# A change to a kernel

A Trainium2 kernel in raw Bass. Each change is traced through the code before it is run; then its result is given, and at the end why.

## The inputs

From the reference program:

~~~python
D_MODEL = 1024
BATCH = 1
SEQ = 256
DEPTH = 2
GRID_W = 64
CTX_LEN = 256
NORM_EPS = 1e-6
ROPE_BASE = 10000.0
DEEPNORM_ALPHA = (2.0 * DEPTH) ** 0.25
DEEPNORM_BETA = (8.0 * DEPTH) ** -0.25
MLA_HEADS = 8
MLA_Q_LORA = 256
MLA_KV_LORA = 128
MLA_NOPE = 64
MLA_ROPE = 32
MLA_V = 64
MLA_SCALE = (MLA_NOPE + MLA_ROPE) ** -0.5
DN_HEADS = 8
DN_HEAD_DIM = 64
DN_WIDTH = DN_HEADS * DN_HEAD_DIM
DN_CONV = 5
DN_CHUNK = 64
GQA_HEADS = 8
GQA_KV_HEADS = 2
GQA_GROUP = GQA_HEADS // GQA_KV_HEADS
GQA_HEAD_DIM = 64
GQA_SCALE = GQA_HEAD_DIM ** -0.5
WINDOW = 128
Q_BLOCK = 128
N_EXPERTS = 64
TOP_K = 8
N_GROUPS = 8
TOPK_GROUPS = 4
EXPERT_DIM = 256
SHARED_DIM = 256
ROUTED_SCALE = 2.5
EXPERT_BLOCK = 128
IN_SIZES = (MLA_Q_LORA, MLA_KV_LORA, MLA_ROPE,
            3 * DN_WIDTH, 2 * DN_HEADS, 2 * DN_HEADS, DN_WIDTH,
            GQA_HEADS * GQA_HEAD_DIM, GQA_KV_HEADS * GQA_HEAD_DIM, GQA_KV_HEADS * GQA_HEAD_DIM,
            3 * D_MODEL)
D_IN = sum(IN_SIZES)
~~~

The reference program's inputs, by name, type and shape:

~~~text
x: float32 [1, 256, 1024]
c: float32 [1, 1024]
ctx: float32 [1, 256, 1024]
c_ctx: float32 [1024]
w_ada: float32 [2, 1024, 6144]
b_ada: float32 [2, 6144]
w_in: float32 [2, 1024, 6336]
mla_q_norm: float32 [2, 256]
mla_kv_norm: float32 [2, 128]
w_uq: float32 [2, 256, 768]
w_ukv: float32 [2, 128, 1024]
dn_conv: float32 [2, 5, 1536]
dn_a_log: float32 [2, 2, 8]
dn_dt_bias: float32 [2, 2, 8]
dn_norm: float32 [2, 64]
gqa_sink: float32 [2, 8]
w_o_mla: float32 [2, 512, 1024]
w_o_dn: float32 [2, 512, 1024]
w_o_gqa: float32 [2, 512, 1024]
w_out: float32 [2, 1024, 1024]
ln1_g: float32 [2, 1024]
ln1_b: float32 [2, 1024]
w_router: float32 [2, 1024, 64]
router_bias: float32 [2, 64]
w_exp_gate: float32 [2, 64, 1024, 256]
w_exp_up: float32 [2, 64, 1024, 256]
w_exp_down: float32 [2, 64, 256, 1024]
w_sh_gate: float32 [2, 1024, 256]
w_sh_up: float32 [2, 1024, 256]
w_sh_down: float32 [2, 256, 1024]
ln2_g: float32 [2, 1024]
ln2_b: float32 [2, 1024]
~~~

## The kernel

This version passes the check below. Parts that the changes do not touch are left out, as marked.

~~~python
from contextlib import ExitStack
import numpy as np
import concourse.bass as bass
from concourse import mybir
F32 = mybir.dt.float32
I32 = mybir.dt.int32
ALU = mybir.AluOpType
ACT = mybir.ActivationFunctionType
AX = mybir.AxisListType
P = 128
D = 1024
KT = D // P
DEPTH = 2
SEG = 256
T = 2 * SEG
NT = T // P
# ... lines 17 to 30 left out
NE, TOPK, NG, TOPG = 64, 8, 8, 4
FE = 256
ROUTED_SCALE = 2.5
CAP = 64
SLOTS = 4
TURNS = (32, 17)
NBASE = TURNS[0] * 2 + 2
UNIT = 32
UNITS = ((4, 2, 4, 2), (2, 2, 4, 2, 1, 4, 1, 1))
ENTRY = 4 * UNIT
FIXED = 4
RANK_A = (2, 3, 0, 4, 5, 1, 6, 7)
RANK_B = (-2, -3, -1, -4, -4, -1, -4, -4)
FIXED_RANK = 256
AFTER_A = 1 << 17
FAR = 1 << 14
MASKED = -1e30
C_DQKV, C_AB, C_GATES = 416, 1952, 3264
ZCH = [(0, 0, 416), (1952, 416, 512), (2464, 928, 512), (2976, 1440, 288)]
ZW = 1728
# ... lines 51 to 57 stand in the diff
    parts = {}
    parts["ident"] = np.eye(P)
    parts["tri0"] = same & (i[:, None] <= i[None, :])
    parts["blk"] = same
# ... lines 62 to 76 left out
    for name, dim in (("m", ROPE), ("g", HD)):
# ... lines 78 to 82 left out
        for f, nm in ((np.cos, "cos"), (np.sin, "sin")):
            tab = f(ang.astype(np.float32)).reshape(2, P, 2 * n).transpose(1, 0, 2)
            parts[nm + name] = tab.reshape(P, 4 * n)
    parts["before"] = i[:, None] < i[None, :]
    parts["ones"] = np.ones((P, P))
    g = np.arange(NG)
# ... lines 89 to 95 stand in the diff
    blocks = blocks_of_turn(1)
    entry = 2 * i[:, None] + np.arange(2)[None, :]
    parts["lista"] = np.array(RANK_A)[entry % 8]
    parts["listb"] = np.array(RANK_B)[entry % 8] + entry // 8
    parts["listkeep"] = entry >= FIXED
    parts["listfix"] = np.where(entry < FIXED, entry, 0)
    parts["blka"] = np.tile(np.array([[ENTRY * RANK_A[j] for j, _, _ in blocks]]), (P, 1))
    parts["blkb"] = np.tile(np.array([[ENTRY * RANK_B[j] + UNIT * u for j, u, _ in blocks]]), (P, 1))
    parts["blkfix"] = np.tile(np.array([[ENTRY * (FIXED_RANK + j) + UNIT * u for j, u, _ in blocks if j < FIXED]]), (P, 1))
    parts["placefix"] = np.tile(ENTRY * (FIXED_RANK + np.arange(FIXED)[None, :]) + 1, (P, 1))
    rows = np.array([UNIT * UNITS[1][e] if e < FIXED else 0 for e in range(NE)])
    parts["rowsfix"] = np.tile(rows[None, :] - 1, (P, 1))
# ... lines 108 to 112 left out
    return np.concatenate([np.asarray(v, np.float32) for v in parts.values()], 1), at
# ... lines 114 to 117 left out
        self.eng, self.sem, self.n = eng, sem, 0
    def add(self, ins):
        ins.then_inc(self.sem, 1)
        self.n += 1
    def sync(self):
        self.eng.wait_ge(self.sem, self.n)
    def run(self, ins):
        self.add(ins)
        self.sync()
def trunk(nc, a, out, depth=DEPTH):
    with ExitStack() as ctx:
# ... lines 129 to 132 left out
        def sem(name):
            if name not in taken:
                taken[name] = shared[len(taken)]
            return taken[name]
# ... lines 137 to 139 left out
        UT = sb("UT", [P, KT, T])
# ... lines 141 to 146 left out
        EXPERT = sb("EXPERT", [1, 2 * P], I32)
        NPAIR = sb("NPAIR", [1, 1], I32)
        IXG = sb("IXG", [P, 10], I32)
        IXV = sb("IXV", [P, 10], I32)
        IXS = sb("IXS", [P, 2], I32)
        BEI = sb("BEI", [P, 2], I32)
        PS = ctx.enter_context(nc.psum_tensor("PS", [P, 8, 512], F32))
# ... lines 154 to 156 left out
        blk_d = nc.dram_tensor("blk_d", [2 * P, 1], I32).ap()
        def cst(name):
            o, n = CAT[name]
            return CB[:, o:o + n]
        ident = cst("ident")
        def ar(off, *dims):
            n = int(np.prod(dims))
            v = AR[:, off:off + n]
            if len(dims) == 1:
                return v
            names = "abcde"[:len(dims)]
            return v.rearrange(f"p ({' '.join(names)}) -> p {' '.join(names)}", **{c: k for c, k in zip(names[1:], dims[1:])})
# ... lines 169 to 231 left out
        SHARED_DOWN = CB[:, P:P + 2 * D].rearrange("p (k n) -> p k n", k=2)
# ... lines 233 to 240 left out
        MOE = ("oh", "ixp", "ixd", "tr", "xt", "gu", "sg", "h", "ht", "hte", "y", "ye")
        moe_dma = [{k: [own_sem(f"s_moe{l}_{k}{q}") for q in range(2)] for k in ("xg", "sc")} for l in range(depth)]
        moe = {}
        later = {}
# ... lines 245 to 283 left out
        KEPT_UNITS = 3
# ... lines 285 to 301 left out
        def stage_start():
            s_c, s_ct, s_cs, s_b, s_ps, s_ev, s_rt, s_mt, s_tp, s_te, s_ted = (
# ... lines 304 to 376 left out
        OT = [ar(ZW * NT, 4, T), ar(ZW * NT + 2048, 4, T), ar(ZW * NT + 4096, 4, T)]
        O_MLA, O_GQA, _ = OT
# ... lines 379 to 383 left out
        def stage_z(l, t0):
            s_ps, s_ea, s_ed = (sem(f"s_z_{x}") for x in ("ps", "ea", "ed"))
            s_g, s_ms, s_rt, s_cn, s_tp, s_te, s_pj, s_pe_, s_rq, s_hp, s_he = (
# ... lines 387 to 503 left out
            def pe(e):
# ... lines 505 to 520 left out
                def turned_latents():
                    for t in range(NT):
# ... lines 523 to 525 left out
                        for k in range(3):
                            if k == 2 or t >= t0:
                                col = Z_CQ + k * P
# ... lines 529 to 604 left out
            s_sc, s_mx, s_ex, s_es, s_p, s_t, s_pt, s_pv, s_o = (sem(nm + x) for x in ("sc", "mx", "ex", "es", "p", "t", "pt", "pv", "o"))
# ... lines 606 to 780 left out
        def half(c):
            return slice(64 * c, 64 * c + 64)
# ... lines 783 to 1058 left out
        def stage_dn_scan(l, t0):
# ... lines 1060 to 1083 left out
            TT = spare(1024, 2, 2, 4, CH)
# ... lines 1085 to 1290 left out
            def act(e, ch):
# ... lines 1292 to 1308 left out
                def other_half(s, v):
                    for g in range(2):
# ... lines 1311 to 1316 left out
                        W = W0 if v == 1 else TT
# ... lines 1318 to 1351 left out
            def dve(e, ch):
# ... lines 1353 to 1401 left out
                def state(s, k):
                    step = 2 * s + k
# ... lines 1404 to 1410 left out
                def output(s, k):
                    if s in outs:
                        step = 2 * (s - outs[0]) + k
# ... lines 1414 to 1531 left out
        def stage_merge(l, t0):
            nm = f"s_mg_"
            s_gp, s_sg, s_op, s_tm, s_mt, s_ld, s_yp, s_ye, s_var, s_std, s_nx, s_next, s_t1, s_u, s_tp, s_te, s_up = (
                sem(nm + x) for x in ("gp", "sg", "op", "tm", "mt", "ld", "yp", "ye", "var", "std", "nx", "next", "t1", "u", "tp", "te", "up"))
# ... lines 1536 to 1549 left out
            up = ar(B0 + 4096 + 8192, 2, D)
# ... lines 1551 to 1555 left out
            made, more = divmod(KEPT_UNITS, nt // 2)
# ... lines 1557 to 1566 left out
                            mat, o = (cst("ident"), o_tile(t, c)) if which == 0 else (cst("rev"), o_tile(BACK[t], 1 - c))
# ... lines 1568 to 1694 left out
            def tail_over(e):
# ... lines 1696 to 1772 left out
            def pool(e, ch):
# ... lines 1774 to 1779 left out
                for i in range(nt):
# ... lines 1781 to 1783 left out
                    e.tensor_copy(up[:, i % 2, :].rearrange("p (k q) -> p k q", k=KT), u[:, i % 2, :].rearrange("p (q k) -> p k q", k=KT)).then_inc(s_up, 1)
            return dict(act=act, pe=pe, dve=dve, pool=pool, sp=sp)
        FS = ar(0, NT, D)
        R0 = 4096
        DEST = ar(R0, NT, NE)
# ... lines 1789 to 1795 stand in the diff
            s_b, s_lg, s_lc, s_lt, s_sc, s_m, s_ct, s_bi, s_be, s_gp, s_sg, s_h, s_hp, s_he, s_yp, s_ye, s_wk, s_placed = (
                sem(nm + x) for x in ("b", "lg", "lc", "lt", "sc", "m", "ct", "bi", "be", "gp", "sg", "h", "hp", "he", "yp", "ye", "wk", "placed"))
            tiles = range(t0, NT)
            nt = len(tiles)
            Q0 = M0 + 2048
            SC, SEL, MK, EQ, CUM, TMP = (ar(Q0 + 256 * i, NT, NE) for i in (0, 1, 2, 4, 5, 7))
            W, RM, TW = (ar(M0 + 7500 + 256 * i, NT, NE) for i in range(3))
            PR = ar(Q0 + 2048, NT, NG, NG)
# ... lines 1804 to 1808 left out
            CNT, NBK, CB_, T64 = (ar(Q0 + 2880 + 64 * i, NE) for i in range(4))
# ... lines 1810 to 1816 left out
            HTs = ar(Q0 + 4224, 2, 2, P)
# ... lines 1818 to 1821 left out
            be, over, v1, v2, CATOT = (sm(268 + i, 1) for i in range(5))
            NA, CA = (ar(Q0 + 4736 + 64 * i, NE) for i in range(2))
            PLA, PLB = (ar(Q0 + 4864 + 80 * i, NBASE) for i in range(2))
            def tb(v, n):
                return v.rearrange("p (o n) -> p o n", o=1).broadcast_to([P, nt, n])
            later["bias", l] = lambda e: e.dma_start(BIAS, a["router_bias"][l:l + 1, :].broadcast_to([P, NE])).then_inc(s_b, 16)
            def act(e, ch):
                e.wait_ge(s_lt, 1)
                e.activation(SC[:, t0:NT].rearrange("p (h c) n -> p h c n", h=2), PS[:, 0, 256:256 + nh].rearrange("p (c h n) -> p h c n", h=2, n=NE), ACT.Sigmoid).then_inc(s_sc, 1)
                def gated(i):
                    e.wait_ge(s_gp, i + 1)
                    if i >= 2:
                        e.wait_ge(s_h, i - 1)
                    e.activation(SGs[:, i % 2], PS[:, 4 + i % 2, 0:FE], ACT.Silu)
                    e.activation(UPs[:, i % 2], PS[:, 4 + i % 2, FE:2 * FE], ACT.Copy).then_inc(s_sg, 1)
                gated(0)
                for i in range(nt):
                    if i + 1 < nt:
                        gated(i + 1)
                    e.wait_ge(s_hp, i + 1)
                    e.activation(HTs[:, i % 2], PS[:, 2, 0:256].rearrange("p (k q) -> p k q", k=2), ACT.Copy).then_inc(s_he, 1)
                    for c in range(2):
                        e.wait_ge(s_yp, 2 * i + c + 1)
                        e.activation(FS[:, t0 + i, c * 512:(c + 1) * 512], PS[:, 3 - 2 * c, :], ACT.Copy).then_inc(s_ye, 1)
                    if t0 and i == nt - 1:
                        e.wait_ge(s_bi, 1)
                        e.dma_start(blk_d.rearrange("(p c) o -> p (c o)", c=2), BEI[:, :]).then_inc(s_be, 16)
                        e.wait_ge(s_be, 16)
                        e.dma_start(EXPERT[:, :], blk_d.rearrange("p o -> o p")).then_inc(s_be, 16)
            def sp_after(e):
                if t0 == 0:
                    e.wait_ge(s_bi, 1)
                    e.dma_start(blk_d.rearrange("(p c) o -> p (c o)", c=2), BEI[:, :]).then_inc(s_be, 16)
                    e.wait_ge(s_be, 16)
                    e.dma_start(EXPERT[:, :], blk_d.rearrange("p o -> o p")).then_inc(s_be, 16)
# ... lines 1857 to 1862 stand in the diff
                        e.wait_ge(s_hp, i - 1)
                    e.tensor_tensor(HS[:, i % 2], SGs[:, i % 2], UPs[:, i % 2], ALU.mult).then_inc(s_h, 1)
                moe[l]["first_gathers"](e)
            last = l == DEPTH - 1
            wg, wu = (SHARED_GATE, SHARED_UP) if last else (slot(("shgu", l), half * KT * FE, KT, FE) for half in range(2))
            def gate_up(e, i, halves):
                t = t0 + i
                if i >= 2:
                    e.wait_ge(s_sg, i - 1)
                for half in halves:
                    for k in range(KT):
                        m = e.matmul(PS[:, 4 + i % 2, half * FE:(half + 1) * FE], UT[:, k, t * P:(t + 1) * P], (wg, wu)[half][:, k, :], start=k == 0, stop=k == KT - 1)
                if halves[-1]:
                    m.then_inc(s_gp, 1)
            def first_gate_up(e):
                if last:
                    for i in range(1, 3):
                        e.wait_ge(s_shared[i], 16)
                else:
                    landed(e, ("shgu", l))
                gate_up(e, 0, range(2))
            later["first_gate_up", l] = first_gate_up
            def pe(e):
                def counts():
                    e.wait_ge(s_m, 1)
                    for t in tiles:
                        for t2 in range(t0, t + 1):
                            m = e.matmul(PS[:, 6, t * NE:(t + 1) * NE], cst("ones" if t2 < t else "before"), MK[:, t2, :], start=t2 == t0, stop=t2 == t)
                    for t in tiles:
                        m = e.matmul(PS[:, 6, 256:256 + NE], cst("ones"), MK[:, t, :], start=t == t0, stop=t == NT - 1)
                    m.then_inc(s_ct, 1)
                def turned_inputs(i):
                    e.wait_ge(s_h, i + 1)
                    if i >= 1:
                        e.wait_ge(s_he, i)
                    for k in range(2):
                        m = e.transpose(PS[:, 2, k * P:(k + 1) * P], HS[:, i % 2, k * P:(k + 1) * P], ident)
                    m.then_inc(s_hp, 1)
                def out(i, c):
                    e.wait_ge(s_he, i + 1)
                    if i >= 1:
                        e.wait_ge(s_ye, 2 * i + c - 1)
                    for k in range(2):
                        m = e.matmul(PS[:, 3 - 2 * c, :], HTs[:, i % 2, k, :], wd[:, k, c * 512:(c + 1) * 512], start=k == 0, stop=k == 1)
                    m.then_inc(s_yp, 1)
                first_rows = moe[l]["first_rows"]
                later["turned", l](e)
                router = ROUTER if last else slot(("rsd", l), 2 * D, KT, NE)
                wd = SHARED_DOWN if last else slot(("rsd", l), 0, 2, D)
                if last:
# ... lines 1913 to 1919 left out
                m.then_inc(s_lg, 1)
                e.wait_ge(s_lc, 1)
                for c in range(nh // P):
                    m = e.transpose(PS[:, 0, 256 + c * P:256 + (c + 1) * P], LOGITS[:, c * P:(c + 1) * P], ident)
                m.then_inc(s_lt, 1)
                if t0:
# ... lines 1926 to 1928 left out
                    counts()
                    out(0, 1)
                    turned_inputs(1)
                    first_rows(e, 0)
                    out(1, 0)
                    first_rows(e, 1)
                    out(1, 1)
                    first_rows(e, 2)
                else:
                    gate_up(e, 1, range(2))
                    turned_inputs(0)
                    out(0, 0)
                    out(0, 1)
                    gate_up(e, 2, range(1))
                    counts()
                    gate_up(e, 2, range(1, 2))
                    turned_inputs(1)
                    out(1, 0)
                    out(1, 1)
                    gate_up(e, 3, range(2))
                    turned_inputs(2)
                    out(2, 0)
# ... lines 1951 to 1957 left out
                e.wait_ge(s_yp, 2 * nt)
                if not last:
                    e.sem_inc(s_wfree, 2)
                e.wait_ge(s_ye, 2 * nt)
            def dve(e, ch):
# ... lines 1963 to 1970 left out
                def sorted_entries():
# ... lines 1972 to 1974 left out
                    ch.run(e.tensor_tensor(DF[:, R], DU[:, R], MK[:, R, 0:FIXED], ALU.mult))
                    ch.run(e.tensor_scalar(DF[:, R], DF[:, R], 1.0, None, ALU.subtract))
                    moe[l]["first_one_hot"](e, 0, DF)
                    moe[l]["first_one_hot"](e, 1, DF)
                    moe[l]["first_index"](e, 0)
                    kind = lambda j: GRP[:, j * NE:(j + 1) * NE]
                    before = lambda j: EXC[:, j * NE:(j + 1) * NE]
                    upto = lambda j: CUMG[:, (j + 1) * NE - 1:(j + 1) * NE]
                    ch.run(e.scalar_tensor_tensor(out=CNT, in0=PS[:, 6, 256:256 + NE], scalar=1.0, in1=cst("rowsfix"), op0=ALU.subtract, op1=ALU.subtract))
                    ch.run(e.tensor_scalar(kind(0), CNT, float(2 * UNIT), None, ALU.is_gt))
                    for m in range(1, nt * P // ENTRY):
                        ch.run(e.scalar_tensor_tensor(out=kind(0), in0=CNT, scalar=float(2 * UNIT + m * ENTRY), in1=kind(0), op0=ALU.is_gt, op1=ALU.add))
                    ch.run(e.scalar_tensor_tensor(out=LEFT, in0=kind(0), scalar=-float(ENTRY), in1=CNT, op0=ALU.mult, op1=ALU.add))
                    ch.run(e.tensor_scalar(kind(1), LEFT, float(UNIT), None, ALU.is_gt))
                    ch.run(e.scalar_tensor_tensor(out=kind(2), in0=LEFT, scalar=0.0, in1=kind(1), op0=ALU.is_gt, op1=ALU.subtract))
                    ch.run(e.tensor_tensor_scan(CUMG, cst("ones")[:, 0:1].broadcast_to([P, 3 * NE]), GRP, 0.0, ALU.mult, ALU.add))
# ... lines 1991 to 1993 left out
                    ch.run(e.tensor_scalar(T64[:, 0:turns], cst("iota")[:, 0:turns], 0.5, v1, ALU.subtract, ALU.is_lt))
# ... lines 1995 to 2013 left out
                    ch.add(e.scalar_tensor_tensor(out=NA, in0=kind(0), scalar=float(ENTRY), in1=cst("rowsfix"), op0=ALU.mult, op1=ALU.add))
                    ch.run(e.scalar_tensor_tensor(out=CA, in0=before(0), scalar=float(ENTRY), in1=cst("rowsfix"), op0=ALU.mult, op1=ALU.subtract))
# ... lines 2016 to 2021 left out
                    ch.run(e.tensor_tensor(DF[:, R], pos[:, :, 0:FIXED], tb(cst("rowsfix")[:, 0:FIXED], FIXED), ALU.is_le))
# ... lines 2023 to 2025 left out
                    places = BASE[:, 0:(turns + 1) * nb].rearrange("p (n b) -> p n b", b=nb)
                    ch.run(e.scalar_tensor_tensor(out=places, in0=cst("iota")[:, 0:turns + 1].rearrange("p (n o) -> p n o", o=1).broadcast_to([P, turns + 1, nb]), scalar=float(ENTRY),
                                                  in1=OFFS.rearrange("p (o b) -> p o b", o=1).broadcast_to([P, turns + 1, nb]), op0=ALU.mult, op1=ALU.add))
                    fixed = cst("blkfix")
                    ch.run(e.tensor_copy(BASE[:, 0:fixed.shape[1]], fixed))
# ... lines 2031 to 2037 stand in the diff
                for t in tiles:
                    for g in range(NG):
# ... lines 2040 to 2065 left out
                ones = cst("ones")[:, 0:NE]
# ... lines 2067 to 2071 left out
                ch.run(e.tensor_tensor(MK[:, R], MK[:, R], EQ[:, R], ALU.add))
                e.sem_inc(s_m, 1)
                row_values()
                ch.run(e.tensor_tensor(W[:, R], SC[:, R], MK[:, R], ALU.mult))
                later["rows_stored", l](e)
                if t0:
                    moe[l]["first_cleared"](e)
                e.wait_ge(s_ct, 1)
                if t0:
                    sorted_entries()
                else:
                    ch.run(e.tensor_copy(CNT, PS[:, 6, 256:256 + NE]))
                    ch.run(e.tensor_scalar(NBK, CNT, 0.0, None, ALU.is_gt))
                    for b in range(1, nt * P // CAP):
                        ch.run(e.scalar_tensor_tensor(out=NBK, in0=CNT, scalar=float(b * CAP), in1=NBK, op0=ALU.is_gt, op1=ALU.add))
                    pos = PS[:, 6, t0 * NE:NT * NE].rearrange("p (t n) -> p t n", t=nt)
                    ch.run(e.tensor_scalar(NA, CNT, float(CAP), None, ALU.is_gt))
                    for m in range(2, T // (2 * CAP) + 1):
# ... lines 2090 to 2097 left out
                    ch.run(e.tensor_scalar(T64[:, 0:TURNS[t0 > 0]], cst("iota")[:, 0:TURNS[t0 > 0]], be, None, ALU.is_lt))
# ... lines 2099 to 2112 left out
                    e.sem_inc(s_bi, 1)
                    ch.run(e.tensor_tensor(T64, CB_, NBK, ALU.subtract))
                    ch.run(e.tensor_scalar(T64, T64, float(CAP), float(AFTER_A), ALU.mult, ALU.add))
                    ch.run(e.scalar_tensor_tensor(out=T64, in0=CA, scalar=-2.0 * CAP, in1=T64, op0=ALU.mult, op1=ALU.add))
                    ch.add(e.tensor_tensor(CA, CA, NA, ALU.subtract))
                    ch.run(e.tensor_scalar(NA, NA, 2.0 * CAP, None, ALU.mult))
                    ch.run(e.tensor_scalar(CA, CA, 2.0 * CAP, 1.0, ALU.mult, ALU.add))
                    ch.add(e.tensor_tensor(DEST[:, R], pos, tb(CA, NE), ALU.add))
# ... lines 2121 to 2137 stand in the diff
                if t0 == 0:
                    ch.run(e.tensor_copy(NPAIR[:, :], n64[0:1]))
                if t0 == 0:
                    moe[l]["first_cleared"](e)
                    e.wait_ge(s_be, 32)
# ... lines 2143 to 2145 left out
            def weights_of_sum(e, ch):
# ... lines 2147 to 2154 left out
                e.sem_inc(s_wk, 1)
            later["weights_of_sum", l] = weights_of_sum
            later["placed", l] = lambda e: e.wait_ge(s_placed, 1)
            later["weights_there", l] = lambda e: e.wait_ge(s_wk, 1)
# ... lines 2159 to 2161 left out
        def stage_experts(l, t0):
            m_ = moe[l] = {k: [sem(f"s_moe_{k}{q}") for q in range(2)] for k in MOE} | moe_dma[l]
            s_own = sem("s_moe_own")
# ... lines 2165 to 2177 stand in the diff
            W = expert_slots()
            blocks = blocks_of_turn(l)
            nb, entries = len(blocks), len(UNITS[l])
            entry_of = [j for j, _, _ in blocks]
# ... lines 2182 to 2187 stand in the diff
                return D // parts_of(b)
            def strip(b, g):
                return slice(g * slots_of(b), (g + 1) * slots_of(b))
            def s(name, q):
                return m_[name][q]
            def pairs(e):
                return e.value_load(NPAIR[0:1, 0:1], min_val=1, max_val=TURNS[l])
            def upto(i, b, first=1):
                return i * (nb // 2) + (b // 2 + first)
            def gather(e, b):
                q, col, h = b % 2, b % nb, parts_of(b)
# ... lines 2199 to 2214 left out
            def first_rows(e, b):
                e.wait_ge(s("oh", b % 2), upto(0, b))
                if b:
                    e.wait_ge(s("ixd", 1 - b % 2), upto(0, b - 1))
                rows_of_slots(e, b)
            m_["first_rows"] = first_rows
            def pool(e, ch):
                e.wait_ge(s("ixd", 0), upto(0, 2))
                e.wait_ge(s("tr", 0), 1)
                gather(e, 2)
                with e.Fori(0, pairs(e)) as i:
                    for b in range(nb + 1):
                        if b < nb:
                            e.wait_ge(s("ixd", 1 - b % 2), upto(i, b + 3))
                            e.sem_inc(s_tick, 1)
                            gather(e, b + 3)
                        if b:
                            e.wait_ge(s("ye", 1 - b % 2), upto(i, b - 1, 2))
                            e.sem_inc(s_tick, 1)
                            scatter(e, b - 1)
# ... lines 2235 to 2241 stand in the diff
                for g in range(parts_of(b)):
                    mm = e.matmul(PS[strip(b, g), 7, 0:1], ROWS[:, q, 0:slots_of(b)], cst("ones")[:, 0:1], start=True, stop=True)
                mm.then_inc(s("ixp", q), 1)
            def hidden(e, b):
# ... lines 2246 to 2251 stand in the diff
                        mm = e.matmul(PS[strip(b, g), 2 + q, 0:FE // step], xt, w[:, g % step::step], start=k == 0, stop=k == KT - 1)
                mm.then_inc(s("gu", q), 1)
            def down(e, i, b):
# ... lines 2255 to 2261 stand in the diff
                mm.then_inc(s("y", q), 1)
            def pe(e):
                for q in range(2):
                    e.sem_inc(s("gu", q), nb // 2 + 1)
                    e.sem_inc(s("ht", q), 1)
                    e.sem_inc(s("y", q), nb // 2)
                e.wait_ge(s("xg", 0), 16)
                transposes(e, 0)
                with e.Fori(0, pairs(e)) as i:
                    for b in range(nb):
                        q, sl, j = b % 2, slot_of[b], entry_of[b]
                        e.wait_ge(s("xt", q), upto(i, b))
                        if blocks[b][1] == 0:
                            e.wait_ge(s("wl", sl), i * (48 * entries // SLOTS) + (j // SLOTS + 1) * 48)
                        e.wait_ge(s("h", q), upto(i, b))
                        hidden(e, b)
                        e.wait_ge(s("xg", 1 - q), upto(i, b + 1) * 16)
                        transposes(e, b + 1)
                        if b:
# ... lines 2281 to 2288 stand in the diff
                        rows_of_slots(e, b + 3)
                    down(e, i, nb - 1)
# ... lines 2291 to 2297 stand in the diff
                with e.Fori(0, pairs(e)) as i:
                    for b in range(nb):
# ... lines 2300 to 2307 stand in the diff
                        e.wait_ge(s("ht", q), upto(i, b, 2))
                        e.wait_ge(s("y", q), upto(i, b, nb // 2))
                        e.activation(HT[:, q, 0:2 * slots_of(b)], PS[:, 4, 0:2 * slots_of(b)], ACT.Copy).then_inc(s("hte", q), 1)
                m_["ahead"](e)
                n = pairs(e)
                for q in range(2):
                    e.wait_ge(s("xg", q), upto(n, 2 - q) * 16)
                    ch.run(e.activation(LAST, ident[:, 0:1], ACT.Copy))
                    e.wait_ge(s("sc", q), upto(n, 0) * 16)
                    ch.run(e.activation(LAST, ident[:, 0:1], ACT.Copy))
            def one_hot(e, b, dest, base, x, own):
                q, n = b % 2, slots_of(b)
                e.tensor_tensor(DC[:, t0:NT].rearrange("p (t o) -> p t o", o=1), dest[:, t0:NT, x],
                                base.rearrange("p (t o) -> p t o", o=1).broadcast_to([P, len(tiles), 1]), ALU.subtract).then_inc(s_own, 1)
# ... lines 2322 to 2328 stand in the diff
            def expert_of(e, entry):
                x = e.value_load(EXPERT[0:1, bass.ds(entry, 1)], min_val=0, max_val=NE - 1)
# ... lines 2331 to 2337 stand in the diff
                e.wait_ge(s_own, own + 1)
                e.tensor_scalar(IXG[:, col:col + 1], IXV[:, col:col + 1], h * FAR | (h * T - 1), None, ALU.bitwise_and).then_inc(s("ixd", q), 1)
            def first_cleared(e):
                for q in range(2):
                    for x in ("h", "ye"):
                        e.sem_inc(s(x, q), 1)
                    e.memset(IXS[:, q:q + 1], 4 * FAR).then_inc(s_own, 1)
                    e.memset(YB[:, q, :], 0.0).then_inc(s_own, 1)
            m_["first_cleared"] = first_cleared
            own_of_one_hot, own_of_index = (4, 7, 11), (10, 14, 15)
            def first_one_hot(e, b, dest):
                j = entry_of[b]
                if t0:
                    one_hot(e, b, dest, cst("blkfix")[:, b:b + 1], slice(j, j + 1), own_of_one_hot[b])
                else:
                    one_hot(e, b, dest, BASE[:, b:b + 1], expert_of(e, j), own_of_one_hot[b])
            def first_index(e, b):
                e.wait_ge(s("ixp", b % 2), upto(0, b))
# ... lines 2356 to 2364 left out
            def dve(e, ch):
                def results(i, b, own):
                    q = b % 2
                    e.wait_ge(s("y", q), upto(i, b, nb // 2 + 1))
# ... lines 2369 to 2375 stand in the diff
                        q = b % 2
                        own = i * (5 * nb) + (16 + 5 * b - (b > 0))
# ... lines 2378 to 2386 stand in the diff
                            own = own + 1
                        e.wait_ge(s("ixp", 1 - q), upto(i, b + 3))
                        indices(e, b + 3, own)
# ... lines 2390 to 2392 left out
        def load_expert(sp, l, sl, x, hidden_done=lambda: None, down_done=lambda: None):
            W, wl = expert_slots(), moe[l]["wl"][sl]
            hidden_done()
            for off, w in ((0, "w_exp_gate"), (2048, "w_exp_up")):
                sp.dma_start(W[:, sl, off:off + 2048], a[w][l, x].rearrange("o (p k) n -> p (o k n)", k=KT)).then_inc(wl, 16)
            down_done()
            sp.dma_start(W[:, sl, 4096:6144], a["w_exp_down"][l, x].rearrange("o (p k) n -> p (o k n)", k=2)).then_inc(wl, 16)
# ... lines 2400 to 2414 left out
        def load_experts(sp, l, done):
            m_ = moe[l]
            blocks = blocks_of_turn(l)
# ... lines 2418 to 2435 left out
        def stage_combine(l, t0):
            more = l < depth - 1
            nm = f"s_cb_"
            s_ld, s_dg, s_sm, s_dn, s_ad, s_var, s_std, s_x, s_tp, s_te, s_ted, s_out = (
                sem(nm + x) for x in ("ld", "dg", "sm", "dn", "ad", "var", "std", "x", "tp", "te", "ted", "out"))
            NB, KB = 8, 2
            per = TOPK // KB
# ... lines 2443 to 2617 left out
        for n in range(len(phases)):
            if n:
                nc.all_engine_barrier(sems_to_clear=range(shared[0].num, shared[-1].num + 1))
            with nc.Block() as block:
                @block.sync
                def _(sp):
                    run_sync(sp, n)
                @block.gpsimd
                def _(pool):
                    run_phase(pool, "pool", n)
                @block.scalar
                def _(act):
                    run_phase(act, "act", n)
                @block.tensor
                def _(pe):
                    run_phase(pe, "pe", n)
                @block.vector
                def _(dve):
# ... lines 2636 to 2657 left out
~~~

## The check

Each version is built for the chip and then run in the instruction-level simulator with its race detector on. The run must end, and the outputs must be finite and agree with the reference within bounds. A version can fail by a data race, a semaphore race, a deadlock, NaN or inf, wrong values, a read of memory that it has not written, or a refusal by the build. The simulator fills memory that was never written with NaN and refuses most reads of bytes that still belong to an earlier tile.

## Change 1, to the kernel above

~~~diff
--- before.py
+++ after.py
@@ -51,7 +51,7 @@
 Z_CQ, Z_CKV, Z_KR, Z_A, Z_B, Z_DZ, Z_GQ, Z_GK, Z_GV = 0, 256, 384, 416, 432, 448, 960, 1472, 1600
 LEVELS = 6
 def blocks_of_turn(l):
-    return [(j, u, min(2, n - u)) for j, n in enumerate(UNITS[l]) for u in range(0, n, 2)]
+    return [(j, 0, n) for j, n in enumerate(UNITS[l])]
 def constants():
     i = np.arange(P)
     same = (i[:, None] // CH) == (i[None, :] // CH)
@@ -89,7 +89,6 @@
     parts["glow"] = np.tile((g[None, :] < g[:, None]).reshape(1, -1), (P, 1))
     parts["rowid"] = i[:, None]
     parts["iota"] = np.tile(i[None, :], (P, 1))
-    parts["slotid"] = np.tile(np.arange(CAP)[None, :], (P, 1))
     parts["first32"] = i[:, None] % 32 == 0
     parts["halfid"] = 2 * FAR + i[:, None] // CAP
     parts["quarterid"] = 4 * FAR + i[:, None] // UNIT
@@ -1789,7 +1788,7 @@
         RV = ar(R0 + 256, NT, NE)
         WK = sm(1000, TOPK, NT)
         M0 = R0 + 512
-        XG = ar(M0, 2, 512)
+        XG = ar(M0, 2, D)
         BASE = ar(M0 + 7300, NBASE * 3)
         def stage_route(l, t0):
             nm = f"s_ro_"
@@ -1857,6 +1856,8 @@
                     e.wait_ge(s_be, 32)
             later["list_there", l] = lambda e: e.wait_ge(s_be, 32)
             def pool(e, ch):
+                later["tail_over", l](e)
+                ch.run(e.memset(XG, 0.0))
                 for i in range(nt):
                     e.wait_ge(s_sg, i + 1)
                     if i >= 2:
@@ -2031,7 +2032,6 @@
                 e.wait_ge(s_lg, 1)
                 e.tensor_copy(LOGITS, PS[:, 0, 0:nh]).then_inc(s_lc, 1)
                 later["tail_over", l](e)
-                ch.run(e.memset(XG, 0.0))
                 e.wait_ge(s_b, 16)
                 e.wait_ge(s_sc, 1)
                 ch.run(e.tensor_tensor(SEL[:, R], SC[:, R], tb(BIAS, NE), ALU.add))
@@ -2121,17 +2121,15 @@
                     ch.run(e.tensor_tensor(TMP[:, R], pos, tb(NA, NE), ALU.is_ge))
                     ch.run(e.tensor_tensor(TMP[:, R], TMP[:, R], tb(T64, NE), ALU.mult))
                     ch.run(e.tensor_tensor(DEST[:, R], DEST[:, R], TMP[:, R], ALU.add))
-                    places = BASE.rearrange("p (n b) -> p n b", b=3)
+                    places = BASE[:, 0:2 * NBASE].rearrange("p (n b) -> p n b", b=2)
                     tb_ = cst("iota")[:, 0:NBASE]
                     ch.run(e.tensor_scalar(be, over, float(CAP), float(AFTER_A), ALU.mult, ALU.add))
-                    ch.add(e.tensor_scalar(places[:, :, 2], tb_, float(CAP), float(AFTER_A), ALU.mult, ALU.add))
+                    ch.add(e.tensor_scalar(places[:, :, 1], tb_, float(CAP), float(AFTER_A), ALU.mult, ALU.add))
                     ch.add(e.tensor_scalar(places[:, :, 0], tb_, 2.0 * CAP, None, ALU.mult))
-                    ch.add(e.tensor_scalar(places[:, :, 1], tb_, 2.0 * CAP, float(CAP), ALU.mult, ALU.add))
                     ch.add(e.tensor_scalar(PLB, tb_, -float(CAP), be, ALU.mult, ALU.add))
                     ch.run(e.tensor_scalar(PLA, tb_, CATOT, None, ALU.is_ge))
                     ch.run(e.tensor_tensor(PLB, PLB, PLA, ALU.mult))
                     ch.run(e.tensor_tensor(places[:, :, 0], places[:, :, 0], PLB, ALU.add))
-                    ch.run(e.scalar_tensor_tensor(out=places[:, :, 1], in0=PLA, scalar=-float(8 * AFTER_A), in1=places[:, :, 1], op0=ALU.mult, op1=ALU.add))
                 ch.run(e.tensor_tensor(DEST[:, R], DEST[:, R], MK[:, R], ALU.mult))
                 e.sem_inc(s_placed, 1)
                 ch.run(e.tensor_scalar(DEST[:, R], DEST[:, R], 1.0, None, ALU.subtract))
@@ -2165,13 +2163,14 @@
             s_tick = sem("s_moe_tick")
             m_["wl"] = [sem(f"s_moe_wl{i}") for i in range(SLOTS)]
             tiles = range(t0, NT)
-            XT = ar(M0 + 1024, 2, 4, P)
-            HB = ar(M0 + 2048, 2, FE)[half(1)]
-            SGL = ar(M0 + 2560, 2, FE)[half(1)]
-            HT = ar(M0 + 3072, 2, P)
-            YB = ar(M0 + 3328, 2, 512)
-            OH = ar(M0 + 4352, NT, CAP)
-            ROWS = ar(M0 + 4608, 2, CAP)
+            free = UT.rearrange("p k n -> p (k n)")
+            XT = free[:, 0:2048].rearrange("p (q k n) -> p q k n", q=2, k=KT)
+            YB = free[:, 2048:4096].rearrange("p (q n) -> p q n", q=2)
+            HB = ar(M0 + 2048, 2, FE)
+            SGL = ar(M0 + 2560, 2, FE)
+            HT = ar(M0 + 3072, 2, 2 * P)
+            OH = ar(M0 + 3584, NT, P)
+            ROWS = ar(M0 + 4608, 2, P)
             DC = ar(M0 + 4864, NT)
             RC = ar(M0 + 4868, NT)
             LAST = ar(M0 + 4872, 1)
@@ -2182,6 +2181,17 @@
             slot_of = [j % SLOTS for j in entry_of]
             def parts_of(b):
                 return 4 // blocks[b % nb][2]
+            def rows_in(b):
+                w = width_of(b)
+                return PS[:, 0:2, :].rearrange("p b n -> p (b n)") if w == D else PS[:, b % 2, 0:w]
+            def rows_out(b):
+                w = width_of(b)
+                return PS[:, 5:7, :].rearrange("p b n -> p (b n)") if w == D else PS[:, 5 + b % 2, 0:w]
+            def gating(b):
+                q, hid = b % 2, 2 * FE // max(2, parts_of(b))
+                if parts_of(b) == 1:
+                    return HB[:, q], SGL[:, q], PS[:, 2 + q, 0:FE], PS[:, 2 + q, FE:2 * FE]
+                return HB[half(1), q, 0:hid], SGL[half(1), q, 0:hid], PS[half(0), 2 + q, 0:hid], PS[half(1), 2 + q, 0:hid]
             def slots_of(b):
                 return P // parts_of(b)
             def width_of(b):
@@ -2235,7 +2245,7 @@
             def transposes(e, b):
                 q = b % 2
                 for k in range(width_of(b) // P):
-                    mm = e.transpose(PS[:, q, k * P:(k + 1) * P], XG[:, q, k * P:(k + 1) * P], ident)
+                    mm = e.transpose(rows_in(b)[:, k * P:(k + 1) * P], XG[:, q, k * P:(k + 1) * P], ident)
                 mm.then_inc(s("tr", q), 1)
             def rows_of_slots(e, b):
                 q = b % 2
@@ -2246,6 +2256,10 @@
                 q, sl, per = b % 2, slot_of[b], width_of(b) // P
                 step = parts_of(b) // 2
                 for k in range(KT):
+                    if not step:
+                        w = W[:, sl, 0:2 * KT * FE].rearrange("p (g n) -> p g n", g=2)[:, :, k * FE:(k + 1) * FE]
+                        mm = e.matmul(PS[:, 2 + q, :].rearrange("p (g n) -> p g n", g=2), XT[:, q, k, :], w, start=k == 0, stop=k == KT - 1)
+                        continue
                     xt = XT[:, q, k % per, strip(b, k // per)]
                     for g in range(parts_of(b)):
                         w = W[:, sl, g // step * 2048 + k * FE:g // step * 2048 + (k + 1) * FE]
@@ -2255,7 +2269,13 @@
                 q, sl, n, cols = b % 2, slot_of[b], slots_of(b), width_of(b)
                 e.wait_ge(s("hte", q), upto(i, b))
                 e.wait_ge(s("ye", q), upto(i, b))
+                e.wait_ge(s("ye", 1 - q), upto(i, b - 1, 2))
                 for k in range(2):
+                    if n == P:
+                        for c in range(2):
+                            w = 4096 + k * D + c * 512
+                            mm = e.matmul(PS[:, 5 + c, :], HT[:, q, k * P:(k + 1) * P], W[:, sl, w:w + 512], start=k == 0, stop=k == 1)
+                        continue
                     for g in range(parts_of(b)):
                         w = 4096 + k * D + g * cols
                         mm = e.matmul(PS[strip(b, g), 5 + q, 0:cols], HT[:, q, k * n:(k + 1) * n], W[:, sl, w:w + cols], start=k == 0, stop=k == 1)
@@ -2281,8 +2301,11 @@
                             down(e, i, b - 1)
                         e.wait_ge(s("h", q), upto(i, b, 2))
                         e.sem_inc(s_tick, 1)
-                        for k in range(blocks[b][2]):
-                            mm = e.transpose(PS[:, 4, k * CAP:(k + 1) * CAP], HB[:, q, k * P:(k + 1) * P], ident[half(1), half(1)])
+                        for k in range(min(2, blocks[b][2])):
+                            if parts_of(b) == 1:
+                                mm = e.transpose(PS[:, 4, k * P:(k + 1) * P], HB[:, q, k * P:(k + 1) * P], ident)
+                            else:
+                                mm = e.transpose(PS[:, 4, k * CAP:(k + 1) * CAP], HB[half(1), q, k * P:(k + 1) * P], ident[half(1), half(1)])
                         mm.then_inc(s("ht", q), 1)
                         e.wait_ge(s("oh", 1 - q), upto(i, b + 3))
                         e.wait_ge(s("ixd", q), upto(i, b + 2))
@@ -2291,7 +2314,7 @@
             def act(e, ch):
                 def turned_rows(b):
                     q, per = b % 2, width_of(b) // P
-                    e.activation(XT[:, q, 0:per], PS[:, q, 0:width_of(b)].rearrange("p (k n) -> p k n", k=per), ACT.Copy).then_inc(s("xt", q), 1)
+                    e.activation(XT[:, q, 0:per], rows_in(b).rearrange("p (k n) -> p k n", k=per), ACT.Copy).then_inc(s("xt", q), 1)
                 e.wait_ge(s("tr", 0), 1)
                 turned_rows(0)
                 later["placed", l](e)
@@ -2300,8 +2323,8 @@
                         q = b % 2
                         e.wait_ge(s("gu", q), upto(i, b, nb // 2 + 2))
                         e.wait_ge(s("h", q), upto(i, b))
-                        hid = 2 * FE // parts_of(b)
-                        e.activation(SGL[:, q, 0:hid], PS[half(0), 2 + q, 0:hid], ACT.Silu).then_inc(s("sg", q), 1)
+                        _, gated, gate, _ = gating(b)
+                        e.activation(gated, gate, ACT.Silu).then_inc(s("sg", q), 1)
                         e.wait_ge(s("tr", 1 - q), upto(i, b + 1))
                         e.wait_ge(s("gu", 1 - q), upto(i, b - 1, nb // 2 + 2))
                         turned_rows(b + 1)
@@ -2322,7 +2345,7 @@
                 e.tensor_copy(RC[:, t0:NT].rearrange("p (t o) -> p t o", o=1), RV[:, t0:NT, x]).then_inc(s_own, 1)
                 e.wait_ge(s_own, own + 2)
                 for t in tiles:
-                    mm = e.tensor_scalar(OH[:, t, 0:n], cst("slotid")[:, 0:n], DC[:, t:t + 1], RC[:, t:t + 1], ALU.is_equal, ALU.mult)
+                    mm = e.tensor_scalar(OH[:, t, 0:n], cst("iota")[:, 0:n], DC[:, t:t + 1], RC[:, t:t + 1], ALU.is_equal, ALU.mult)
                 mm.then_inc(s_own, 1)
                 e.wait_ge(s_own, own + 3)
                 e.tensor_reduce(ROWS[:, q, 0:n], OH[:, t0:NT, 0:n].rearrange("p t n -> p n t"), AX.X, ALU.add).then_inc(s("oh", q), 1)
@@ -2331,7 +2354,9 @@
                 return bass.ds(x, 1)
             def indices(e, b, own):
                 q, col, h = b % 2, b % nb, parts_of(b)
-                if h == 2:
+                if h == 1:
+                    e.tensor_scalar(IXV[:, col:col + 1], PS[:, 7, 0:1], 0.5, float(FAR), ALU.mult, ALU.add).then_inc(s_own, 1)
+                elif h == 2:
                     e.tensor_scalar(IXV[:, col:col + 1], PS[:, 7, 0:1], cst("halfid"), None, ALU.add).then_inc(s_own, 1)
                 else:
                     e.tensor_scalar(IXV[:, col:col + 1], PS[:, 7, 0:1], 2.0, cst("quarterid"), ALU.mult, ALU.add).then_inc(s_own, 1)
@@ -2369,7 +2394,7 @@
                     e.wait_ge(s("sc", q), upto(i, b) * 16)
                     e.tensor_copy(IXS[:, q:q + 1], IXV[:, b:b + 1]).then_inc(s_own, 1)
                     e.wait_ge(s_own, own + 1)
-                    e.tensor_copy(YB[:, q, 0:width_of(b)], PS[:, 5 + q, 0:width_of(b)]).then_inc(s("ye", q), 1)
+                    e.tensor_copy(YB[:, q, 0:width_of(b)], rows_out(b)).then_inc(s("ye", q), 1)
                 later["list_there", l](e)
                 with e.Fori(0, pairs(e)) as i:
                     for b in range(nb):
@@ -2378,9 +2403,10 @@
                         one_hot(e, b + 3, DEST, BASE[:, bass.ds(i * nb + b + 3, 1)], expert_of(e, (i + (b + 3) // nb) * entries + entry_of[(b + 3) % nb]), own)
                         e.wait_ge(s("sg", q), upto(i, b))
                         e.wait_ge(s("ht", q), upto(i, b))
-                        n = blocks[b][2]
+                        n = min(2, blocks[b][2])
                         pairs_of = lambda v: v.rearrange("p (c k) -> p k c", k=n)
-                        e.tensor_tensor(HB[:, q, 0:n * P].rearrange("p (k c) -> p k c", k=n), pairs_of(SGL[:, q, 0:n * P]), pairs_of(PS[half(1), 2 + q, 0:n * P]), ALU.mult).then_inc(s("h", q), 1)
+                        made, gated, _, up = gating(b)
+                        e.tensor_tensor(made.rearrange("p (k c) -> p k c", k=n), pairs_of(gated), pairs_of(up), ALU.mult).then_inc(s("h", q), 1)
                         own = own + 3
                         if b:
                             results(i, b - 1, own)
~~~

### Trace

Step 1. Inventory of the diff.
- `blocks_of_turn`: one block per entry, of up to 4 units. Layer 0 gives widths 4,2,4,2 (nb 6 to 4); layer 1 gives 2,2,4,2,1,4,1,1 (nb 10 to 8).
- `slotid` leaves the constants.
- `XG` grows to 2×1024.
- Pool of the route: calls `tail_over` and clears `XG`; DVE loses that clear.
- Layer 0 `places`: stride 3 to 2, with the middle row removed.
- `XT` and `YB` move into `UT`; `HB`, `SGL`, `HT`, `OH`, `ROWS` change size or place.
- New helpers `rows_in` (banks 0-1), `rows_out` (banks 5-6), `gating` (banks 2-3).
- `transposes`, `hidden`, `down`: a one-part form; `down` gains a wait on the other `ye`.
- PE transposes of `HB`, ACT `turned_rows` and Silu: use the helpers.
- `one_hot` uses `iota`; `indices` gains `h == 1`.
- `results` and the DVE product use the helpers.

Step 2. Block counts. nb is 4 and 8, both even, so `q = b % 2` keeps its parity across turns and `upto` stays whole. `slot_of` still follows entries. The number of blocks with j < FIXED in layer 1 is 4, and `first_one_hot` takes columns 0 to 2. `own` is `i * (5 * nb) + ...`; a block still adds five increments (three in `one_hot`, one in `results`, one in `indices`), with the first `h == 1` branch also incrementing `s_own` once. The counts agree.

Step 3. `BASE`. Layer 0 reads column `i * nb + b + 3`; the last turn i=31, b=3 gives 130. `places` covers 2×66 = 132 columns, so 130 is written. Layer 1 writes (17+1)×8 = 144 of 198. Both are in range.

Step 4. `XG`. It ends at M0+2048, which is where `Q0` begins, so `SC` is untouched. Pool clears it with `ch.run` after `later["tail_over", l](e)`, and `first_gathers` follows on Pool, so clear and gather are ordered by the wait. The body of `tail_over` is left out; whether one more caller suits it cannot be seen. `slotid` is replaced by `iota`, 128 columns wide, enough for n = 128.

Step 5. PSUM banks 0 and 1 for a 1024-wide block. Could `transposes(b+1)` overwrite what `turned_rows(b)` reads? PE has passed `e.wait_ge(s("xt", q), upto(i, b))` before, so block b has been copied out. For block 0 of layer 0, bank 1 last held shared output c=1; `e.wait_ge(s_ye, 2 * nt)` ends the route's PE stream, so ACT has read it. Closed.

Step 6. Banks 5 and 6. `down(b)` waits `ye` of q at `upto(i, b)` and `ye` of 1-q at `upto(i, b - 1, 2)`. At i=0, b=0 the second is -1+2 = 1, met by the increment of `first_cleared`. At i=0, b=1 it is 0+2 = 2, met by `results(0, 0)`. DVE does `results(b-1)` in its iteration b after the product, and PE does `down(b)` in iteration b+1, so there is no cycle.

Step 7. One-part arithmetic. `hidden` writes gate to columns 0:256 and up to 256:512 of one bank, 512 fp32, legal. Silu reads the first half, and DVE multiplies by the second after `sg`. The `HB` transposes fill 256 columns of bank 4, `HT` takes `2 * slots_of(b)` = 256, and `down` reads `k * n` with n = 128. The index is value×0.5+FAR, consistent in scale with value+2·FAR and 2·value+4·FAR for the other widths. No fault here.

Step 8. `OH` now lies at Q0+1536 to Q0+2048, `TMP`'s range included. In layer 0 the last printed use of `TMP` is the addition to `DEST`, before the one-hots. In layer 1 the places of `DU` and `DF` are left out, so nothing is concluded from them.

Step 9. `XT` in `UT`. Who still reads `UT` when ACT first writes `XT`? `turned_rows(0)` waits for `tr`, which PE raises in `transposes(e, 0)` after its whole route stream. The Trainium skill states that matmuls complete in program order, so every `gate_up` read is over. Closed.

Step 10. `YB` in `UT`: `free[:, 2048:4096]`. `UT` is [P, 8, 512], so these columns are k = 4 to 7 for every token. The first write is not `results` but `first_cleared`: `e.memset(YB[:, q, :], 0.0).then_inc(s_own, 1)`, issued by DVE inside the route stage. Formerly `YB` lay in scratch at M0+3328, so this early clear had nothing to do with `UT`.

Layer 0, t0 = 0, nt = 4. PE's printed order is `gate_up(e, 2, range(1))`, `counts()`, `gate_up(e, 2, range(1, 2))`, `turned_inputs(1)`, `out(1, 0)`, `out(1, 1)`, `gate_up(e, 3, range(2))`. `counts` raises `s_ct`. Both later `gate_up` calls read `UT[:, k, t * P:(t + 1) * P]` for k = 0 to 7; for t = 3, k = 4 that is flat 2048+384 to 2048+511, inside `YB[:, 0]`.

DVE passes `e.wait_ge(s_ct, 1)`, computes the places, increments `s_placed`, copies `NPAIR`, and calls `first_cleared`. `s_ct` covers only PE work up to the counts. Does another wait cover the rest? `e.wait_ge(s_be, 32)` stands after the clear, and it depends on `s_bi`, which DVE raises itself. The printed DVE waits between `s_ct` and the memset are its own `ch` waits; none names `s_gp`, `s_sg`, `s_yp` or `s_ye`. So `gate_up(3)` and the memset are unordered.

Step 11. The reverse direction: could PE be held until the memset? `gate_up(3)` waits `s_sg` ≥ 2, from ACT, and the `out` calls wait `s_he` and `s_ye`. None comes from DVE's clear. If the clear ran first, tokens 256 to 511 would lose half their shared-expert inputs, giving wrong values; the missing order comes first.

Step 12. Layer 1 has the same shape: `if t0:` calls `first_cleared` even before `e.wait_ge(s_ct, 1)`. PE's lines 1926 to 1928 are left out, so the place of `gate_up(1)` cannot be seen. Layer 0 suffices. Lines 2099 to 2112 and 2137 are not fully shown either, but `s_bi` follows the first of these and no printed line suggests a wait on PE there.

Step 13. Weighing. The counts, banks, widths and index arithmetic hold as printed. The missing order between DVE's clear of `YB` and PE's remaining reads of `UT` holds on every schedule of layer 0, and a race detector should report it before any output is compared. Wrong values rank second. The forecast is a data race on SBUF; the doubt left is an unseen wait.

Verdict before the run: it fails with a data race (chance of passing: 13 in 100).

### Result

The version failed with a data race.

~~~text
RaceCondition: Single-core race (core 0)
WRITE(UT) without proper synchronization with prior op READ(UT) which is PE instruction #4450, but this WRITE is only synchronized with PE instructions through #4445.
Prior Instruction I-8642 :  PE Matmult out=[dt.float32@PS_set+2304:[[4096, 128], [1, 256]]] in=[dt.float32@BIG_set+39168:[[40192, 128], [1, 256]], dt.float32@UT_set+2304:[[4096, 128], [1, 128]]] start_tensor_calc=False stop_tensor_calc=False tile_size=(128, 128) tile_position=(0, 0) 
Current Instruction I-9469 : DVE Memset out=[dt.float32@UT_set+2048:[[4096, 128], [1, 1024]]] mode=Const constant=0  update:S[s_stage73]++1
~~~

## Trying a fix

Step 10 found this: DVE instruction I-9469 is the clear of `YB[:, 0]` (columns 2048 to 3071 of `UT`), and PE's I-8642 reads 2304 to 2431 in a later `gate_up`. A repair can put a wait on `s_gp` before both `first_cleared` calls.

~~~diff
--- before.py
+++ after.py
@@ -2076,4 +2076,5 @@
                 later["rows_stored", l](e)
                 if t0:
+                    e.wait_ge(s_gp, nt)
                     moe[l]["first_cleared"](e)
                 e.wait_ge(s_ct, 1)
@@ -2137,4 +2138,5 @@
                     ch.run(e.tensor_copy(NPAIR[:, :], n64[0:1]))
                 if t0 == 0:
+                    e.wait_ge(s_gp, nt)
                     moe[l]["first_cleared"](e)
                     e.wait_ge(s_be, 32)
~~~

The last matmul of each `gate_up` raises `s_gp`, so a count of `nt` covers every read of `UT` by the shared expert. The printed waits of PE, ACT and Pool on that path need nothing that DVE does after the clear, so no cycle shows. The risk is a second fault hidden behind this one: the larger `OH` over left-out scratch, or the clear of `XG` on Pool. That risk is moderate. Chance of passing: 72 in 100.

The patched version passed the check.

The run confirms that both waits together close the race and end the run; the patched version was not run on a chip. Neither wait ran alone, so layer 1's need is unproven. It cures the fault; in layer 0 the clear can no longer overlap the last `gate_up`. By the printed code, issuing `counts()` after `gate_up(e, 3, range(2))` would also order layer 0 (not run). "each `gate_up` raises `s_gp`" is false: `gate_up(e, 2, range(1))` raises nothing.

## Why change 1 failed

Before change 1 the same memset was harmless, because `YB` lay at `M0 + 3328`, apart from `UT`. A wait covers only the work issued up to the increment that it counts, so `s_ct` says nothing of matmuls that follow the counts.

The rule comes from the message; the Trainium skill's architecture page likewise calls unsynchronised access to one memory a real hazard. A chip may zero inputs still to be read (not run).

The trace in hindsight. Step 10 decided it: the early clear of `YB` in `UT` with only `s_ct` behind it. It listed both later `gate_up` calls but followed `gate_up(3)`; the pair reported is tile 2's up half, k = 4, which likely belongs to the earlier of the two in layer 0.

Step 11 is false in part: "tokens 256 to 511 would lose half their shared-expert inputs". For tokens 256 to 383 the gate half was issued before `counts()`, so only the up projection could lose k = 4 to 7. Step 1 errs on a detail without effect: the PE transposes of `HB` gain a one-part branch on `parts_of` but use none of the new helpers. Step 12 errs likewise in saying that line 2137 is not fully shown: the diff prints it, as `ch.run(e.tensor_scalar(DEST[:, R], DEST[:, R], 1.0, None, ALU.subtract))`, and it holds no wait on PE.

Steps 10 and 13 rested on left-out lines; the result settles that no unseen wait orders the pair. The patched version's pass shows no fault under the check from step 8's layer 1 aliasing or step 4's `tail_over`. Step 12 stays open, since the patched version waits in both layers.

To carry over. When a buffer moves into memory that an earlier stage still reads, list every write to it, initial clears included, and check that each is ordered after the last of those reads of its bytes, and not only after an increment issued partway through them.
